# A change to a kernel

A Trainium2 kernel in raw Bass. Each change is traced through the code before it is run; then its result is given, and at the end why.

## The inputs

From the reference program:

~~~python
D_MODEL = 1024
BATCH = 1
SEQ = 1024
DEPTH = 1
DEC_BATCH = 8
DEC_SEQ = 4
PAST_LEN = 2048
PAGE_SIZE = 128
DH = 64
NSA_H = 8
NSA_KVH = 2
NSA_R = NSA_H // NSA_KVH
CMP_L = 32
CMP_S = 16
CMP_HID = 128
SEL_L = 64
SEL_N = 16
WIN = 512
SSD_H = 8
SSD_P = 64
SSD_INNER = SSD_H * SSD_P
SSD_G = 2
SSD_N = 64
SSD_CONV = 4
SSD_CONV_DIM = SSD_INNER + 2 * SSD_G * SSD_N
SSD_CHUNK = 128
DIL_PAIRS = ((128, 1), (512, 4), (2048, 16))
DIL_HG = 4
DIL_H = DIL_HG * len(DIL_PAIRS)
MEM_LEN = 256
MEM_H = 4
MEM_DH = 64
D_FF = 2816
FFN_CONV = 3
Q_BLOCK = 128
EPS = 1e-6
NEG = -1.0e30
FORCE_BONUS = 1.0e4
IN_SIZES = (NSA_H * DH, 6 * NSA_KVH * DH, 3 * NSA_H, SSD_INNER, SSD_CONV_DIM, SSD_H, 3 * DIL_H * DH, 3 * D_MODEL)
IN_COLS = sum(IN_SIZES)
kernel_name = 'hybrid_nsa_ssd_dilated_decoder_step'
~~~

The reference program's inputs, by name, type and shape:

~~~text
x_prompt: float32 [1, 1024, 1024]
x_sample: float32 [8, 4, 1024]
cache_nsa_kv: float32 [1, 160, 128, 4, 2, 64]
cache_nsa_win: float32 [1, 8, 512, 2, 2, 64]
state_ssm: float32 [1, 8, 8, 64, 64]
state_ssd_conv: float32 [1, 8, 3, 768]
cache_dil_w128: float32 [1, 8, 128, 2, 4, 64]
cache_dil_w512: float32 [1, 8, 512, 2, 4, 64]
cache_dil_w2048: float32 [1, 8, 2048, 2, 4, 64]
cache_mem_kv: float32 [1, 8, 256, 2, 4, 64]
state_ffn_conv: float32 [1, 8, 2, 5632]
page_table: int32 [8, 16]
mem_prompt: float32 [1, 256, 1024]
norm_g: float32 [1, 6, 1024]
w_in: float32 [1, 1024, 7968]
nsa_pe: float32 [1, 2, 32, 64]
nsa_cmp_w1: float32 [1, 2, 2048, 128]
nsa_cmp_w2: float32 [1, 2, 128, 64]
ssd_conv_w: float32 [1, 4, 768]
ssd_conv_b: float32 [1, 768]
ssd_dt_bias: float32 [1, 8]
ssd_a_log: float32 [1, 8]
ssd_d: float32 [1, 8]
ssd_norm_g: float32 [1, 512]
w_br_a: float32 [1, 512, 1024]
w_br_b: float32 [1, 512, 1024]
w_br_c: float32 [1, 256, 1024]
w_out: float32 [1, 1024, 1024]
mem_norm_g: float32 [1, 1024]
w_mq: float32 [1, 1024, 256]
w_mkv: float32 [1, 1024, 512]
w_mo: float32 [1, 256, 1024]
ffn_w_up: float32 [1, 1024, 5632]
ffn_conv_w: float32 [1, 3, 5632]
ffn_conv_b: float32 [1, 5632]
ffn_w_down: float32 [1, 2816, 1024]
~~~

## The kernel

This version passes the check below. Parts that the changes do not touch are left out, as marked.

~~~python
from contextlib import ExitStack
import numpy as np
import concourse.bass as bass
from concourse import mybir
F32 = mybir.dt.float32
I32 = mybir.dt.int32
ALU = mybir.AluOpType
ACT = mybir.ActivationFunctionType
AX = mybir.AxisListType
P = 128
D = 1024
DK = D // P
SEQ = 1024
PT = SEQ // P
DB, DT = 8, 4
NS = DB * DT
TOK = SEQ + NS
TILES = [(t * P, P) for t in range(PT)] + [(SEQ, NS)]
PAST = 2048
# ... lines 20 to 22 left out
NSA_H, KVH, NSA_R = 8, 2, 4
CMP_L, CMP_S, HID = 32, 16, 128
SEL_L, SEL_N = 64, 16
WIN = 512
SH, SP, SG, SN = 8, 64, 2, 64
# ... lines 28 to 31 left out
DG = 4
DILH = DG * len(DIL)
MEM = 256
# ... lines 35 to 40 left out
NCMP_P = (SEQ - CMP_L) // CMP_S + 1
NSEL = -(-(PAST + DT) // SEL_L)
C_Q = 0
# ... lines 44 to 67 left out
    def ps(self, name, shape):
        return self.stack.enter_context(self.nc.psum_tensor(f"{self.name}_{name}", shape, F32))
# ... lines 70 to 81 left out
class Lane:
    def __init__(self, steps, pe=None, act=None, dve=None, pool=None, sp=None):
        self.steps = steps
        self.pe, self.act, self.dve, self.pool, self.sp = pe, act, dve, pool, sp
def together(nc, *plan):
    order = sorted((start + (k + 0.5) * length / lane.steps, i)
                   for i, (lane, start, length) in enumerate(plan) for k in range(lane.steps))
    def turns(eng, programs, early=False):
        own = [program(eng) if program else iter(()) for program in programs]
        if early:
            for program in own:
                next(program, None)
        for _, i in order:
            next(own[i], None)
        done = object()
        while own:
            own = [program for program in own if next(program, done) is not done]
    with nc.Block() as block:
        @block.tensor
        def _(pe):
            turns(pe, [lane.pe for lane, _, _ in plan])
        @block.scalar
        def _(act):
            turns(act, [lane.act for lane, _, _ in plan])
        @block.vector
        def _(dve):
            turns(dve, [lane.dve for lane, _, _ in plan])
        @block.gpsimd
        def _(pool):
            clear(nc, pool)
            turns(pool, [lane.pool for lane, _, _ in plan], True)
        @block.sync
        def _(sp):
            turns(sp, [lane.sp for lane, _, _ in plan], True)
class Dense:
    RING = 4
    def __init__(self, nc, st, u_T, ins, proj, graw, parts):
        self.u_T, self.proj, self.graw, self.parts = u_T, proj, graw, parts
        self.third = TOK // 3
        self.w = st.sb("w", [P, 2, max(DK * (n if kind == "proj" else 2 * P) for kind, _, n in parts)])
        self.ob = st.sb("ob", [P, self.RING, max(n if kind == "proj" else self.third for kind, _, n in parts)])
        self.ps = [st.ps(f"ps{i}", [P, 512]) for i in range(2)]
        self.w_in = [st.sem("w0_in"), st.sem("w1_in")]
        self.product = st.sem("product")
        self.copied = [st.sem("copied_even"), st.sem("copied_odd")]
# ... lines 127 to 129 left out
        own = [[(i, j) for j in range(9 if kind == "proj" else 6)] for i, (kind, _, _) in enumerate(parts)]
# ... lines 131 to 137 left out
        for i, (kind, _, _) in enumerate(parts):
# ... lines 139 to 141 left out
    def view(self, i):
        kind, _, n = self.parts[i]
        if kind == "proj":
            return self.w[:, i % 2, 0:DK * n].rearrange("p (k n) -> p k n", n=n)
        return self.w[:, i % 2, 0:DK * 2 * P].rearrange("p (k b n) -> p k b n", b=2, n=P)
    def chunk(self, u):
        i, j = self.units[u]
        kind, _, n = self.parts[i]
# ... lines 150 to 152 left out
        kind, _, n = self.parts[i]
# ... lines 154 to 160 left out
    def load(self, sp, i):
        kind, a, n = self.parts[i]
        if kind == "proj":
            sp.dma_start(self.view(i), self.w_k[:, :, a:a + n]).then_inc(self.w_in[i % 2], 16)
        else:
            for x in range(2):
                m, b = divmod(a + x, 3)
                sp.dma_start(self.view(i)[:, :, x, :], self.w_gate[:, :, b, m * P:(m + 1) * P]).then_inc(self.w_in[i % 2], 16)
    def store(self, sp, u):
        i, j = self.units[u]
        kind, a, n = self.parts[i]
        rows, cols = self.shape(u)
        sp.wait_ge(self.copied[u % 2], u // 2 + 1)
        if self.chunk(u):
            wide_ones = 4 if n % 4 == 0 else 3
            out = self.proj[SEQ:TOK, a:a + wide_ones * cols].rearrange("t (c j) -> c t j", j=cols)
            sp.dma_start(out, self.ob[0:wide_ones * NS, u % self.RING, 0:cols]).then_inc(self.stored[u % self.RING], 16)
            if n % 4:
                sp.dma_start(self.proj[SEQ:TOK, a + 3 * cols:a + n],
                             self.ob[3 * NS:P, u % self.RING, 0:n - 3 * cols]).then_inc(self.stored[u % self.RING], 16)
        elif kind == "proj":
            r0 = TILES[j][0]
            sp.dma_start(self.proj[r0:r0 + rows, a:a + n], self.ob[0:rows, u % self.RING, 0:n]).then_inc(self.stored[u % self.RING], 16)
        else:
            x, c = divmod(j, 3)
            m, b = divmod(a + x, 3)
            sp.dma_start(self.graw[b, m * P:(m + 1) * P, c * self.third:(c + 1) * self.third],
                         self.ob[:, u % self.RING, 0:self.third]).then_inc(self.stored[u % self.RING], 16)
    def written(self, sp, n_units):
        for s in range(self.RING):
            sp.wait_ge(self.stored[s], self.stored_by(s, n_units))
    def lane(self, n_units, on_act=(0,), ready=None, settle=True, follows=False, followed=False):
        lo, hi = self.taken, self.taken + n_units
        self.taken = hi
        parts, third, ring = self.parts, self.third, self.RING
        def pe_program(pe):
            for u in range(lo, hi):
                i, j = self.units[u]
                kind, a, n = parts[i]
                rows, cols = self.shape(u)
                if j == 0:
                    pe.wait_ge(self.w_in[i % 2], self.landed[i])
                if ready is not None and i <= 1:
                    pe.wait_ge(ready, 2 * (j + 1))
                if u >= 2:
                    pe.wait_ge(self.copied[u % 2], u // 2)
                for k in range(DK):
                    if self.chunk(u):
                        for c in range(4):
                            c0, c1 = c * cols, min((c + 1) * cols, n)
                            mm = pe.matmul(self.ps[u % 2][c * NS:(c + 1) * NS, 0:c1 - c0], self.u_T[:, k, SEQ:TOK],
                                           self.view(i)[:, k, c0:c1], start=(k == 0), stop=(k == DK - 1))
                    elif kind == "proj":
                        r0 = TILES[j][0]
                        mm = pe.matmul(self.ps[u % 2][0:rows, 0:cols], self.u_T[:, k, r0:r0 + rows], self.view(i)[:, k, :],
                                       start=(k == 0), stop=(k == DK - 1))
                    else:
                        x, c = divmod(j, 3)
                        mm = pe.matmul(self.ps[u % 2][:, 0:cols], self.view(i)[:, k, x, :], self.u_T[:, k, c * third:(c + 1) * third],
                                       start=(k == 0), stop=(k == DK - 1))
                    if k < DK - 1:
                        yield
                mm.then_inc(self.product, 1)
                yield
        def copy_out(eng, copy, sides):
            for u in range(lo, hi):
                for _ in range(DK - 1):
                    yield
                if u % 2 in sides:
                    rows, cols = self.shape(u)
                    eng.wait_ge(self.product, u + 1)
                    if u >= ring:
                        eng.wait_ge(self.stored[u % ring], self.stored_by(u % ring, u))
                    narrow = self.chunk(u) and 4 * cols - parts[self.units[u][0]][2]
                    if narrow:
                        copy(self.ob[3 * NS:P, u % ring, 0:cols - narrow], self.ps[u % 2][3 * NS:P, 0:cols - narrow])
                        rows = 3 * NS
                    copy(self.ob[0:rows, u % ring, 0:cols], self.ps[u % 2][0:rows, 0:cols]).then_inc(self.copied[u % 2], 1)
                yield
        def act_program(act):
            return copy_out(act, act.copy, on_act)
        def dve_program(dve):
            return copy_out(dve, dve.tensor_copy, [side for side in range(2) if side not in on_act])
        def sp_program(sp):
# ... lines 245 to 247 left out
            elif not follows:
                self.written(sp, lo)
            yield
            for u in range(lo, hi):
                for i in range(2, len(parts)):
                    if u in self.loaded_from[i]:
                        sp.wait_ge(self.product, self.over[i - 2])
                        self.load(sp, i)
                if u > lo or follows:
                    self.store(sp, u - 1)
                for _ in range(DK):
                    yield
            if not followed:
                self.store(sp, hi - 1)
            if settle:
                yield
                self.written(sp, hi)
        return Lane(DK * n_units, pe_program, act_program, dve_program, None, sp_program)
def front_lanes(nc, st, ins, outs, u_T, x_rows, ident, ident_in, copied):
    RING = 4
    cols = 2 * DG * DH
    tiles = [(r0, m, x_rows(t), u_T, 0) for t, (r0, m) in enumerate(TILES)]
    n, own = len(tiles), len(tiles) + MEM // P
    xt = st.sb("x", [P, RING, D])
# ... lines 272 to 276 left out
    w = st.sb("w", [P, DK, cols])
    rows = junk[:, :].rearrange("p (t c) -> p t c", c=cols)
    ps = st.ps("ps", [P, 4, P])
# ... lines 280 to 285 left out
    def pe_tiles(pe, ts):
        for t in ts:
            m = tiles[t][1]
            for j in range(2):
                pe.wait_ge(scaled, 2 * t + 2)
                if t or j:
                    pe.wait_ge(copied, 2 * t + j)
# ... lines 293 to 304 left out
    def pe_memory(pe):
        yield from pe_tiles(pe, second)
        pe.wait_ge(w_in, 16)
        pe.wait_ge(copied, 2 * own)
# ... lines 309 to 353 left out
    def dve_tiles(dve, ts):
        for t in ts:
            r0, m, _, out_T, g = tiles[t]
            if t + 1 < own:
                scale(dve, t + 1)
            for j in range(2):
                dve.wait_ge(turned, 2 * t + j + 1)
                dve.tensor_tensor(out_T[:, 4 * j:4 * j + 4, r0:r0 + m], ps[:, :, 0:m],
                                  wide(gcol[:, g, 4 * j:4 * j + 4], m), ALU.mult).then_inc(copied, 1)
# ... lines 363 to 369 left out
    def dve_memory(dve):
        yield from dve_tiles(dve, second)
        for t in range(MEM // P):
# ... lines 373 to 375 left out
            dve.tensor_copy(rows[:, t, :], ps[:, :, :].rearrange("p a b -> p (a b)")[:, 0:cols]).then_inc(kv_copied, 1)
# ... lines 377 to 432 left out
def copies_lane(moves, moved):
    def act_program(act):
        for target, source in moves:
# ... lines 436 to 442 stand in the diff
    CW, CX = SEQ, SEQ + WIN + P
    WP = CX + NCMP_P + 1
    raw = st.sb("raw", [P, 4, 4, P])
    q_T = st.sb("q_T", [P, NSA_R, SEQ])
# ... lines 447 to 449 left out
    vcs = st.sb("vcs", [NCMP_P, P])
# ... lines 451 to 454 left out
    probs = st.sb("probs", [P, 3, KVH, WP])
    probs_T = st.sb("probs_T", [P, 4, 4, P])
    tops = st.sb("tops", [P, 3, KVH, 6])
    neg = st.sb("neg", [P, 3, KVH, 3])
# ... lines 459 to 467 stand in the diff
    topped, shifted, exped, inverted, weighted = (st.sem(x) for x in ("topped", "shifted", "exped", "inverted", "weighted"))
    turned, pv, out_made = st.sem("turned"), st.sem("pv"), st.sem("out_made")
    copied = [st.sem("copied_act"), st.sem("copied_dve")]
# ... lines 471 to 475 left out
    def units(i):
# ... lines 477 to 484 left out
        for part in sorted(sel + win + [("cmp", 0, n_cmp(i), TX + 8 * (PT - 1 - i), CX, 4)], key=lambda x: x[1] - x[2]):
            m = part[2] - part[1]
            for unit in out:
                col, last = unit[-1]
                at = col + last[2] - last[1]
# ... lines 490 to 492 left out
            else:
                out.append([(0, part)])
        return out
    def width_of(i, br):
        return (n_cmp(i), (i + 1) * P, min(i + 1, WIN // P + 1) * P)[br]
# ... lines 498 to 502 left out
        both = sel + win
# ... lines 504 to 506 left out
        unit0.append(unit0[-1] + len(units(i)))
        group0.append(group0[-1] + len(blocks(i)))
    def n_units(s):
# ... lines 510 to 525 stand in the diff
    raw_count = [sum(16 * (1 if preps[x][0] == "k" else KVH) for x in range(p % 4, p + 1, 4)) for p in range(len(preps))]
    def pe_program(pe):
        def turn(group, parts):
            if group >= 2:
                pe.wait_ge(copied[group % 2], group // 2)
            for at, src in enumerate(parts):
                mm = pe.transpose(T[group % 2][0:src.shape[1], at, :], src, ident[:, :])
            mm.then_inc(turned, 1)
        def score(s, j):
# ... lines 535 to 548 stand in the diff
            if j == 0:
                pe.wait_ge(weighted, 6 * (s + 1))
            group = group0[s] + j
            turn(group, [probs[:, s % 3, g, c:c + m] for c, m, _, _ in blocks(steps[s][1])[j] for g in range(KVH)])
        def values(s, j):
            group, last = group0[s] + j, n_groups(s) - 1
            pe.wait_ge(copied[group % 2], group // 2 + 1)
            if j == 0 and s >= 2:
                pe.wait_ge(out_made, s - 1)
            pairs = blocks(steps[s][1])[j]
            for at, (c, m, b, t) in enumerate(pairs):
                for g in range(KVH):
# ... lines 561 to 567 stand in the diff
            turn(p, [raw[:, p % 4, t, :] for t in range(4)])
            yield
        for side in range(2):
            pe.wait_ge(copied[side], len(preps) // 2)
        pe.wait_ge(kv_in, 16 * 4)
        for s in range(2):
# ... lines 574 to 592 stand in the diff
        if group % 2 == 0:
            eng.copy(out, src).then_inc(copied[0], 1)
        else:
            eng.tensor_copy(out, src).then_inc(copied[1], 1)
    def copy_preps(eng, side):
        for group, (_, _, _, out) in enumerate(preps):
# ... lines 599 to 601 left out
    def copy_probs(eng, s, j, side):
        group = group0[s] + j
        if group % 2 == side:
            pairs = blocks(steps[s][1])[j]
            m, w = pairs[0][1], 2 * len(pairs)
            if group >= group0[0] + 4:
# ... lines 608 to 617 stand in the diff
        act.wait_ge(gate_in, 16)
        act.activation(eg[:, :, :], eg[:, :, :], ACT.Exp, scale=-1.0).then_inc(gate_exped, 1)
        yield from copy_preps(act, 0)
        for br in range(3):
            exp(0, br)
        yield
        yield
        def take_out(s):
            r, i = steps[s]
# ... lines 627 to 643 stand in the diff
            r, i = steps[s]
            u = unit0[s] + j
            if i == 0 and j == 0:
                dve.wait_ge(tables, 2 * (r + 1))
            if j == 0 and s >= 3:
                dve.wait_ge(turned, group0[s - 2])
            parts = units(i)[j]
# ... lines 651 to 657 stand in the diff
        def shift(s):
            i = steps[s][1]
            t = tops[:, s % 3, :, :]
            for g in range(KVH):
                dve.wait_ge(biased[g], unit0[s + 1])
            if i >= 4:
                dve.tensor_tensor(t[:, :, 0:4:2], t[:, :, 0:4:2], t[:, :, 1:4:2], ALU.max).then_inc(topped, 1)
                dve.wait_ge(topped, sum(x >= 4 for _, x in steps[0:s + 1]))
            dve.tensor_scalar(neg[:, s % 3, :, 1:3], t[:, :, 0:4:2], -1.0e20, -(DH ** -0.5), ALU.max, ALU.mult)
            dve.tensor_scalar(neg[:, s % 3, :, 0:1], t[:, :, 4:5], -1.0e20, -(DH ** -0.5), ALU.max, ALU.mult).then_inc(shifted, 1)
        def weight(s):
            r, i = steps[s]
            dve.wait_ge(exped, 6 * (s + 1))
            gate = eg[:, i, :].rearrange("p (g x) -> p g x", g=KVH)[:, :, 3 * r:3 * r + 3]
            dve.scalar_tensor_tensor(rs[:, s % 3], sums[:, s % 3], 1.0e-30, gate, ALU.max, ALU.mult).then_inc(inverted, 1)
            dve.wait_ge(inverted, 2 * s + 1)
            dve.reciprocal(rs[:, s % 3], rs[:, s % 3]).then_inc(inverted, 1)
            dve.wait_ge(inverted, 2 * s + 2)
            for br in range(3):
                for g in range(KVH):
                    x = probs[:, s % 3, g, first_col[br]:first_col[br] + width_of(i, br)]
                    dve.tensor_scalar(x, x, rs[:, s % 3, g, br:br + 1], None, ALU.mult).then_inc(weighted, 1)
# ... lines 680 to 683 left out
        for s in range(2):
            for j in range(n_units(s)):
                bias(s, j)
            shift(s)
            if s == 0:
# ... lines 689 to 704 stand in the diff
                h = g * NSA_R + r
                pool.tensor_scalar(scaled[:, r % 2, g, :], tab[:, :], slopes[:, h:h + 1], None, ALU.mult).then_inc(tables, 1)
        pool.wait_ge(tab_in, 32)
# ... lines 708 to 710 left out
        for _ in range(len(preps) + 2):
            yield
        for s in range(n):
            r, i = steps[s]
            if i == 0 and 1 <= r < NSA_R - 1:
# ... lines 716 to 722 stand in the diff
    def sp_program(sp):
        def load_raw(p):
            kind, x, a, _ = preps[p]
# ... lines 726 to 739 left out
        sp.dma_start(kc[:, :], kc_T[DB, :, 0:NCMP_P]).then_inc(kv_in, 16)
        sp.dma_start(vcs[:, :], vc[DB, 0:NCMP_P, :]).then_inc(kv_in, 16)
        yield
        for p in range(len(preps)):
            if 1 <= p and p + 3 < len(preps):
# ... lines 745 to 747 left out
        yield
        for s in range(n):
            r, i = steps[s]
# ... lines 751 to 762 stand in the diff
    TW = 3 * P
    raw = st.sb("raw", [P, 2, PT, P])
    q_T = st.sb("q_T", [P, 2, SEQ])
# ... lines 766 to 770 left out
    probs = st.sb("probs", [P, 4, 2, 2 * P])
# ... lines 772 to 775 left out
    S = [st.ps(f"S{h}", [P, 2, 2 * P]) for h in range(2)]
    T = [st.ps(f"T{i}", [P, 4, P]) for i in range(2)]
    O = st.ps("O", [P, 2, P])
    raw_in, v_in, tab_in = st.sem("raw_in"), [st.sem("v0_in"), st.sem("v1_in")], st.sem("tab_in")
    scores, biased = st.sem("scores"), [st.sem("biased0"), st.sem("biased1")]
    shifted, exped, turned, pv, out_made = (st.sem(x) for x in ("shifted", "exped", "turned", "pv", "out_made"))
    copied = [st.sem("copied_act"), st.sem("copied_dve")]
# ... lines 783 to 813 left out
    preps = [(which, a) for which in range(2) for a in range(0, PT, 4)]
# ... lines 815 to 818 left out
    pairs = [(s, s + 1) for s in range(0, n_steps, 2)]
# ... lines 820 to 827 left out
    def pe_program(pe):
        def turn(group, parts):
            if group >= 2:
                pe.wait_ge(copied[group % 2], group // 2)
# ... lines 832 to 839 left out
        def score(s):
            n, t = divmod(s, PT)
            if t == 0:
                for x in range(NP - 2, NP):
                    group = prep_group[n, x]
                    pe.wait_ge(copied[group % 2], group // 2 + 1)
            keys = key_tiles(s)
            for h in range(2):
                d = slice(h * DH, (h + 1) * DH)
                if s >= 2:
                    pe.wait_ge(biased[h], s - s % 2)
# ... lines 851 to 853 left out
        def turn_probs(s):
            pe.wait_ge(exped, 2 * (s + 1))
            turn(turn_group[s], [probs[:, s % 4, h, e * P:(e + 1) * P] for e in range(len(key_tiles(s))) for h in range(2)])
        def values(s):
            n, t = divmod(s, PT)
            group, keys = turn_group[s], key_tiles(s)
            if t == 0:
                pe.wait_ge(v_in[n % 2], v_total[n])
            pe.wait_ge(copied[group % 2], group // 2 + 1)
            if s >= 2:
                pe.wait_ge(out_made, s - s % 2)
            for e, tile in enumerate(keys):
                for h in range(2):
                    d = slice(h * DH, (h + 1) * DH)
                    mm = pe.matmul(O[d, s % 2, :], v[:, n % 2, tile, d], probs_T[:, s % 4, 2 * e + h, :],
                                   start=(e == 0), stop=(e == len(keys) - 1))
            mm.then_inc(pv, 1)
# ... lines 871 to 894 left out
    def copy_group(eng, group, out_, src):
        eng.wait_ge(turned, group + 1)
        if group % 2 == 0:
            eng.copy(out_, src).then_inc(copied[0], 1)
        else:
            eng.tensor_copy(out_, src).then_inc(copied[1], 1)
# ... lines 901 to 905 left out
    def copy_probs(eng, s, side):
        group, w = turn_group[s], 2 * len(key_tiles(s))
        if group % 2 == side:
            if s >= 4:
                eng.wait_ge(pv, s - 3)
            copy_group(eng, group, probs_T[:, s % 4, 0:w, :], T[side][:, 0:w, :])
    def act_program(act):
        def exp(s):
            n, t = divmod(s, PT)
            act.wait_ge(shifted, s // 2 + 1)
            for h in range(2):
                x = probs[:, s % 4, h, 0:len(key_tiles(s)) * P]
                act.activation(x, x, ACT.Exp, scale=DH ** -0.5, bias=stat[:, n % 2, t, h:h + 1],
                               accum_out=stat[:, n % 2, t, 2 + h:3 + h]).then_inc(exped, 1)
# ... lines 920 to 937 left out
    def dve_program(dve):
        def bias(s):
            n, t = divmod(s, PT)
            if t == 0:
                dve.wait_ge(tables, 2 * (n + 1))
                if n >= 2:
                    dve.wait_ge(stored, stored_total[n - 2])
            if s >= 4:
                dve.wait_ge(turned, turn_group[s - 4] + 1)
            dve.wait_ge(scores, s - s % 2 + 2)
            keys = len(key_tiles(s))
            cols = slice(0, 2 * P) if keys == 2 else slice(2 * P, TW)
            for h in range(2):
                dve.tensor_tensor_reduce(probs[:, s % 4, h, 0:keys * P], S[h][:, s % 2, 0:keys * P],
                                         scaled[:, 2 * (n % 2) + h, cols], 1.0, -3.0e38, ALU.add, ALU.max,
                                         tops[:, s % 2, h:h + 1]).then_inc(biased[h], 1)
        def shift(a, b):
            n, t = divmod(a, PT)
            for h in range(2):
                dve.wait_ge(biased[h], b + 1)
            dve.tensor_scalar(stat[:, n % 2, t:t + 2, 0:2], tops[:, :, :], -1.0e20, -(DH ** -0.5), ALU.max, ALU.mult).then_inc(shifted, 1)
# ... lines 959 to 961 left out
        def take_out(s):
            n, t = divmod(s, PT)
            dve.wait_ge(pv, s - s % 2 + 2)
            dve.tensor_copy(in_tokens(n, t), tile_like(n, O[:, s % 2, :])).then_inc(out_made, 1)
# ... lines 966 to 988 left out
    def pool_program(pool):
# ... lines 990 to 998 left out
        for _ in range(NP + 1):
            yield
        for a, _ in pairs:
# ... lines 1002 to 1008 left out
    def sp_program(sp):
# ... lines 1010 to 1032 left out
        for _ in range(NP + 1):
            yield
        for s, _ in pairs:
# ... lines 1036 to 1054 left out
def compress_lane(nc, st, ins, proj, kc_T, vc, ident, written):
    assert (NCMP + 1) * CMP_S <= PAST and CMP_L == 2 * CMP_S
    LP = CMP_S // 2
    cols = 2 * KVH * DH
    per_page = PAGE // CMP_S
    rows = st.sb("rows", [P, 2, CMP_S, cols])
# ... lines 1061 to 1066 left out
    bias = st.sb("bias", [P, 2])
# ... lines 1068 to 1072 left out
    T = [st.ps(f"T{i}", [P, 4, P]) for i in range(2)]
    H = [st.ps(f"H{i}", [P, KVH, P]) for i in range(2)]
    both = st.ps("O", [P, 2, P])
    O = [both[:, s, :] for s in range(2)]
# ... lines 1077 to 1079 left out
    copied = [st.sem("copied_act"), st.sem("copied_dve")]
# ... lines 1081 to 1083 left out
    setup, biased, bias_made = st.sem("setup"), st.sem("biased"), st.sem("bias_made")
    seqs = DB + 1
    SUB = 7
# ... lines 1087 to 1094 left out
    def sp_program(sp):
# ... lines 1096 to 1111 left out
        for n in range(seqs):
            for i in range(SUB):
# ... lines 1114 to 1116 left out
                part = (i + SUB - 2) % SUB
# ... lines 1118 to 1124 left out
    def pool_program(pool):
# ... lines 1126 to 1154 left out
    def pe_program(pe):
# ... lines 1156 to 1158 left out
        for n in range(seqs):
# ... lines 1160 to 1174 left out
            for s in range(2):
# ... lines 1176 to 1179 left out
                for l in range(2 * LP):
                    j, lp = divmod(l, LP)
                    r0 = s * KVH * LP + lp
# ... lines 1183 to 1217 left out
    def act_program(act):
        yield
        for n in range(seqs):
            m, blocks = size(n)
            yield from copy_groups(act, n, 0)
            for s in range(2):
# ... lines 1224 to 1228 left out
                act.activation(gate[:, s, :, 0:blocks], H[s][:, :, 0:blocks], ACT.Sigmoid,
                               bias=bias[:, s:s + 1]).then_inc(gated, 1)
# ... lines 1231 to 1238 left out
    def dve_program(dve):
# ... lines 1240 to 1264 left out
def ssd(nc, ins, outs, proj, y_b, ident, beside):
# ... lines 1266 to 1269 left out
    with Stage(nc, "ssd") as st:
# ... lines 1271 to 1310 left out
        R = [st.ps(f"R{i}", [P, NH2, P]) for i in range(2)]
# ... lines 1312 to 1318 left out
        def col(name, c=None):
# ... lines 1320 to 1758 left out
        last = Lane(DB + 2, last_pe, last_act, last_dve, None, last_sp)
        together(nc, *beside, (setup, 0.085, 0.085), (front, 0.145, 0.675), (scan, 0.22, 0.675), (last, 0.9, 0.08))
def nsa_sample_lane(nc, st, ins, proj, kc_T, vc, o_cmp, o_sel, o_win, ident):
    NB, BS = 2, DB // 2
    RS = KVH * NSA_R * DT
# ... lines 1764 to 1775 left out
    vcs = st.sb("vcs", [P, BS, P])
# ... lines 1777 to 1789 left out
    T = [st.ps(f"T{i}", [P, 4, P]) for i in range(2)]
    S = [st.ps(f"S{i}", [P, 512]) for i in range(2)]
    I = st.ps("I", [P, P])
    O = st.ps("O", [P, 3, P])
# ... lines 1794 to 1797 left out
    turned, scores, biased = st.sem("turned"), st.sem("scores"), st.sem("biased")
    copied = [st.sem("copied_even"), st.sem("copied_odd")]
# ... lines 1800 to 1808 left out
    NSTEP = 3 + 4 + 1 + 2 * (SEL_N // 8) + 1 + 2 + 1
# ... lines 1810 to 1819 left out
        for br, o in enumerate((o_cmp, o_win, o_sel)):
# ... lines 1821 to 1849 left out
        rows = proj[t0:t0 + BS * DT, C_KV + 2 * P:C_KV + 6 * P].rearrange("x (i s c) -> x i s c", i=2, s=2)
# ... lines 1851 to 1865 left out
        for _ in range(LEAD):
# ... lines 1867 to 1934 left out
    def copy(dve, g, pairs):
        dve.wait_ge(turned, g + 1)
        for out_, src in pairs:
            mm = dve.tensor_copy(out_, src)
        mm.then_inc(copied[g % 2], 1)
    def turned_into(g, k):
        bank = T[g % 2]
# ... lines 1942 to 1952 left out
        def exp(b, br):
            lo, hi = branch[br]
            act.wait_ge(shifted, b * 3 + br + 1)
            act.activation(sc[:, lo:hi], sc[:, lo:hi], ACT.Exp, bias=stat[:, 1, br:br + 1], scale=DH ** -0.5,
                           accum_out=stat[:, 2, br:br + 1]).then_inc(exped, 1)
# ... lines 1958 to 1972 left out
        for _ in range(LEAD):
# ... lines 1974 to 1993 left out
        for _ in range(LEAD):
# ... lines 1995 to 2008 left out
            def bias(u):
                dve.wait_ge(scores, b * len(units) + u + 1)
                for c, m, dst in units[u]:
                    dve.tensor_tensor(sc[:, dst:dst + m], S[u % 2][:, c:c + m], tab[:, dst:dst + m], ALU.add).then_inc(biased, 1)
            def shift(br, done):
                lo, hi = branch[br]
                dve.wait_ge(biased, b * adds + done)
                link(dve.tensor_reduce(stat[:, 0, br:br + 1], sc[:, lo:hi], AX.X, ALU.max))
                dve.tensor_scalar(stat[:, 1, br:br + 1], stat[:, 0, br:br + 1], -(DH ** -0.5), None, ALU.mult).then_inc(shifted, 1)
# ... lines 2018 to 2109 left out
def dil_sample_lanes(nc, st, ins, proj, o_dil, od_s, ident):
    NG, HD, R = len(DIL), DG * DH, 3
# ... lines 2112 to 2135 left out
    bank = st.ps("T", [P, 4, P])
    T, O = bank[:, 0:3, :], bank[:, :, :].rearrange("p a c -> p (a c)")
# ... lines 2138 to 2280 left out
        at = [0]
# ... lines 2282 to 2384 left out
    third, half = TOK // 3, SEQ // 2
# ... lines 2386 to 2402 left out
        part = st.sb("part", [P, 2, 2, third])
# ... lines 2404 to 2410 left out
        turned, copied = st.sem("turned"), st.sem("copied")
# ... lines 2412 to 2589 left out
def project_down(nc, lhs_T, weight, gain_row, x_rows, out_rows, ident, rows_out):
    KH, HALF, C, PAIRS = FFK // 2, D // 2, D // 4, PT // 2
# ... lines 2592 to 2597 left out
    def after(m, p=PAIRS - 1):
# ... lines 2599 to 2830 left out
def ffn_up(nc, ins, outs, u_T, g_T, w, w_in, taps, ident, moved, rows_out):
    quarter, half = TOK // 4, TOK // 2
    KH = DK // 2
# ... lines 2834 to 2840 left out
    NB = DFF // P
    cut = SEQ - 3 * quarter
# ... lines 2843 to 2851 left out
    with Stage(nc, "ffn") as st:
        S = st.sb("S", [P, 3, KH, P])
        T = st.sb("T", [P, 3, KH, half])
# ... lines 2855 to 2859 left out
        last = st.sb("last", [P, 2, NB, tail])
        ps = [st.ps(f"ps{i}", [P, 512]) for i in range(RING)]
        st_ps = st.ps("st_ps", [P, 2, DB * pad])
        ready = st.sem("ready")
# ... lines 2864 to 2877 left out
        def bank(p, x):
            return ps[ORDER.index((p, x)) % RING]
# ... lines 2880 to 3120 left out
def tail(nc, ins, g_T, u_T, up_w, up_in, w_out_in, keys_in, x_first, mem_kv, x_rows, x2, gain_cols, gain_rows, ident):
    HD, MT, RING, C = DG * DH, MEM // P, 5, D // 4
    SCALE = DH ** -0.5
    mix_T, w_out, SLOT = g_T[:, 0:DK, :], g_T[:, DK:2 * DK, 0:D], 2 * DK
    with Stage(nc, "tail") as st:
# ... lines 3126 to 3138 left out
        probs = st.sb("probs", [P, DG, MEM])
        probs_T = st.sb("probs_T", [P, DG * MT, P])
        q_T = st.sb("q_T", [P, 2, 2, P])
# ... lines 3142 to 3153 left out
        S = [st.ps(f"S{i}", [P, 512]) for i in range(2)]
# ... lines 3155 to 3597 left out
        def c_dve(dve):
            for t in range(PT):
# ... lines 3600 to 3612 left out
                dve.tensor_tensor(probs[:, :, :], probs[:, :, :], wide(stat[:, 3, :], MEM), ALU.mult).then_inc(normed, 1)
# ... lines 3614 to 3619 left out
        def c_act(act):
            for t in range(PT):
# ... lines 3622 to 3636 left out
                act.copy(probs_T[:, 4:8, :], T_c[:, :, :]).then_inc(copied_c, 1)
# ... lines 3638 to 3641 left out
                act.copy(o_T[:, t % 2], T_c[:, 0:2, :]).then_inc(copied_c, 1)
# ... lines 3643 to 3743 left out
def decoder_step(nc, ins, outs):
# ... lines 3745 to 3748 left out
    proj = scratch("proj", [TOK, C_MG])
    kc_T, vc = scratch("kc_T", [DB + 1, P, P]), scratch("vc", [DB + 1, P, P])
# ... lines 3751 to 3755 left out
    ident = const.sb("ident", [P, P])
# ... lines 3757 to 3761 left out
    def x_rows(t):
        r0, m = TILES[t]
# ... lines 3764 to 3770 left out
    def y_rows(t):
        r0, m = TILES[t]
# ... lines 3773 to 3775 left out
    oa_T = scratch("oa_T", [NSA_R, P, SEQ])
# ... lines 3777 to 3779 left out
    with Stage(nc, "mixer") as part:
        u_T = part.sb("u_T", [P, DK, TOK])
# ... lines 3782 to 3785 left out
        with Stage(nc, "d") as d_st:
            dense = Dense(nc, d_st, u_T, ins, proj, graw, parts)
            with Stage(nc, "front") as own_f, Stage(nc, "cmp") as own:
                normed = own_f.sem("normed")
                norm, memory = front_lanes(nc, own_f, ins, outs, u_T, x_rows, ident, ident_in, normed)
                together(nc, (norm, 0, 0.16), (dense.lane(18, ready=normed, settle=False, followed=True), 0.015, 0.225), (dense.lane(18, follows=True), 0.24, 0.66),
                         (compress_lane(nc, own, ins, proj, kc_T, vc, ident, lambda sp: dense.written(sp, 27)), 0.09, 0.91),
                         (memory, 0.25, 0.3))
            with Stage(nc, "nsas") as own:
                together(nc, (dense.lane(72, (), settle=False), 0, 1),
                         (nsa_sample_lane(nc, own, ins, proj, kc_T, vc, o_cmp, o_sel, o_win, ident), 0.01, 0.97))
            with Stage(nc, "dilp") as own, Stage(nc, "dils") as own_s:
                prompt = dil_prompt_lane(nc, own, ins, proj, o_dil, od_T, ident)
                scores, values = dil_sample_lanes(nc, own_s, ins, proj, o_dil, od_s, ident)
                together(nc, (dense.lane(36, settle=False), 0, 1), (prompt, 0.08, 0.9),
# ... lines 3801 to 3807 stand in the diff
        g_T = part.sb("g_T", [P, FFK, TOK])
        taps = part.sb("taps", [P, 4, 2 * (DFF // P)])
        w_out_in = [nc.alloc_semaphore(f"w_out_in{i}") for i in range(4)]
# ... lines 3811 to 3816 left out
        def early_keys(eng):
            for b in range(DB):
                at = b % 2 * MEM * 2
                raw = g_T[:, 2 * DK + 1 + b // 2, at:at + MEM * 2].rearrange("p (t c) -> p t c", c=DG * DH)
# ... lines 3821 to 3825 left out
        with Stage(nc, "up") as inner:
            u_T = inner.sb("u_T", [P, DK, TOK])
# ... lines 3828 to 3838 left out
def constants():
# ... lines 3840 to 3846 left out
    own = p - np.arange(P)[None]
# ... lines 3848 to 3850 left out
        both = banded(p + P - np.arange(2 * P)[None], reach)
# ... lines 3852 to 3874 left out
    last = (PAST + t) // SEL_L
    assert (blk * SEL_L <= PAST).all()
    forced = FORCE * ((blk == 0) | (blk == last) | (blk == last - 1))
    _, t, h = (a.reshape(-1, 1) for a in np.indices((DB, DT, DG)))
# ... lines 3879 to 3907 left out
    arrays, ins, outs = {}, {}, {}
# ... lines 3909 to 3911 left out
        ins[name] = nc.dram_tensor(name, a.shape, mybir.dt.from_np(a.dtype), kind="ExternalInput").ap()
# ... lines 3913 to 3917 left out
~~~

## The check

Each version is built for the chip and then run in the instruction-level simulator with its race detector on. The run must end, and the outputs must be finite and agree with the reference within bounds. A version can fail by a data race, a semaphore race, a deadlock, NaN or inf, wrong values, a read of memory that it has not written, or a refusal by the build. The simulator fills memory that was never written with NaN and refuses most reads of bytes that still belong to an earlier tile.

## Change 1, to the kernel above

~~~diff
--- before.py
+++ after.py
@@ -436,7 +436,7 @@
             act.dma_start(target, source).then_inc(moved, 16)
             yield
     return Lane(len(moves), act=act_program)
-def nsa_prompt_lane(nc, st, ins, proj, kc_T, vc, oa_T, ident):
+def nsa_prompt_lane(nc, st, ins, proj, kc_T, vc, oa_T, ident, dense):
     assert SEQ // SEL_L <= SEL_N and KVH == 2
     TC, TX = SEQ, SEQ + P
     WT = TX + NCMP_P
@@ -459,9 +459,9 @@
     sums = st.sb("sums", [P, 3, KVH, 3])
     rs = st.sb("rs", [P, 3, KVH, 3])
     oa = st.sb("oa", [P, NSA_R, SEQ])
-    S = [st.ps(f"S{g}", [P, 512]) for g in range(KVH)]
+    S = [[st.ps(f"S{x}{g}", [P, 512]) for g in range(KVH)] for x in range(2)]
     T = [st.ps(f"T{i}", [P, 4, P]) for i in range(2)]
-    O = [st.ps(f"O{i}", [P, P]) for i in range(2)]
+    O = [dense.ps[i][:, dense.third:dense.third + P] for i in range(2)]
     raw_in, kv_in, tab_in = [st.sem(f"raw{i}_in") for i in range(4)], st.sem("kv_in"), st.sem("tab_in")
     gate_in, gate_exped, gate_made = st.sem("gate_in"), st.sem("gate_exped"), st.sem("gate_made")
     scores, biased = st.sem("scores"), [st.sem("biased0"), st.sem("biased1")]
@@ -510,16 +510,14 @@
         return len(units(steps[s][1])) if s < n else 0
     def n_groups(s):
         return len(blocks(steps[s][1]))
-    def sections(s):
-        return max(n_units(s + 2), n_pairs(s), 3)
-    def n_pairs(s):
-        return (n_groups(s) + 1) // 2
-    def whole_at(s, j):
-        if j == 0 and s >= 1 and n_pairs(s - 1) == sections(s - 1):
-            return s - 1
-        return s if j == n_pairs(s) else None
-    def pair_of(s, j):
-        return range(2 * j, min(2 * j + 2, n_groups(s)))
+    def half_of(count, x):
+        cut = -(-count // 2)
+        return range(cut) if x == 0 else range(cut, count)
+    def groups_of(s, x, y):
+        part = half_of(n_groups(s), x)
+        return part[0:2] if y == 0 else part[2:]
+    def units_of(s, x):
+        return half_of(n_units(s), x)
     preps = [("k", b, a, k_T[:, b, a * P:(a + 4) * P]) for b in range(2) for a in range(0, PT, 4)]
     preps += [("q", r, a, q_T[:, r, a * P:(a + 4) * P]) for r in range(NSA_R) for a in range(0, PT, 4)]
     assert len(preps) == group0[0]
@@ -535,14 +533,14 @@
             r, i = steps[s]
             u = unit0[s] + j
             for g in range(KVH):
-                if u >= 1:
-                    pe.wait_ge(biased[g], u)
+                if u >= 2:
+                    pe.wait_ge(biased[g], u - 1)
             parts = units(i)[j]
             for at, (col, (kind, a, b, _, _, _)) in enumerate(parts):
                 for g in range(KVH):
                     d = slice(g * DH, (g + 1) * DH)
                     keys = kc[d, a:b] if kind == "cmp" else k_T[d, 0 if kind == "sel" else 1, a:b]
-                    mm = pe.matmul(S[g][:, col:col + b - a], q_T[d, r, i * P:(i + 1) * P], keys, start=True, stop=True)
+                    mm = pe.matmul(S[u % 2][g][:, col:col + b - a], q_T[d, r, i * P:(i + 1) * P], keys, start=True, stop=True)
                     if at == len(parts) - 1:
                         mm.then_inc(scores, 1)
         def turn_probs(s, j):
@@ -561,7 +559,7 @@
                     d = slice(g * DH, (g + 1) * DH)
                     mm = pe.matmul(O[s % 2][d, :], vcs[0:m, d] if b is None else v[:, b, t, d],
                                    probs_T[0:m, group % 4, 2 * at + g, :],
-                                   start=(j == 0 and at == 0), stop=(j == last and at == len(pairs) - 1))
+                                   start=(j == 0 and at == 0), stop=(j == last and at == len(pairs) - 1), skip_group_check=True)
             mm.then_inc(pv, 1)
         for p in range(len(preps)):
             pe.wait_ge(raw_in[p % 4], raw_count[p])
@@ -574,19 +572,18 @@
             for j in range(n_units(s)):
                 score(s, j)
             yield
-        before = []
         for s in range(n):
-            for j in range(sections(s)):
-                for x in pair_of(s, j):
-                    turn_probs(s, x)
-                if j < n_units(s + 2):
+            for x in range(2):
+                for j in groups_of(s, x, 0):
+                    turn_probs(s, j)
+                yield
+                for j in groups_of(s, x, 1):
+                    turn_probs(s, j)
+                for j in units_of(s + 2, x):
                     score(s + 2, j)
-                for x in before:
-                    values(*x)
-                before = [(s, x) for x in pair_of(s, j)]
-                yield
-        for x in before:
-            values(*x)
+                for j in half_of(n_groups(s), x):
+                    values(s, j)
+                yield
         yield
     def copy_group(eng, group, out, src):
         eng.wait_ge(turned, group + 1)
@@ -608,10 +605,10 @@
                 eng.wait_ge(pv, group - group0[0] - 3)
             copy_group(eng, group, probs_T[0:m, group % 4, 0:w, :], T[side][0:m, 0:w, :])
     def act_program(act):
-        def exp(s, br):
+        def exp(s, br, heads=range(KVH)):
             i = steps[s][1]
             act.wait_ge(shifted, s + 1)
-            for g in range(KVH):
+            for g in heads:
                 x = probs[:, s % 3, g, first_col[br]:first_col[br] + width_of(i, br)]
                 act.activation(x, x, ACT.Exp, scale=DH ** -0.5, bias=neg[:, s % 3, g, br:br + 1],
                                accum_out=sums[:, s % 3, g, br:br + 1]).then_inc(exped, 1)
@@ -627,17 +624,21 @@
             act.wait_ge(pv, group0[s + 1] - group0[0])
             act.copy(oa[:, r, i * P:(i + 1) * P], O[s % 2][:, :]).then_inc(out_made, 1)
         for s in range(n):
-            for j in range(sections(s)):
-                for x in pair_of(s, j):
-                    copy_probs(act, s, x, 0)
-                if s + 1 < n and j < 2:
-                    for br in ((1,), (2, 0))[j]:
-                        exp(s + 1, br)
-                if whole_at(s, j) is not None:
-                    take_out(whole_at(s, j))
-                yield
-        if n_pairs(n - 1) == sections(n - 1):
-            take_out(n - 1)
+            for x in range(2):
+                for y in range(2):
+                    for j in groups_of(s, x, y):
+                        copy_probs(act, s, j, 0)
+                    if s >= 1 and x == 0 and y == 0:
+                        take_out(s - 1)
+                    if s + 1 < n and x == 0:
+                        if y == 0:
+                            exp(s + 1, 1, (0,))
+                        else:
+                            exp(s + 1, 1, (1,))
+                            exp(s + 1, 2)
+                            exp(s + 1, 0)
+                    yield
+        take_out(n - 1)
         yield
     def dve_program(dve):
         def bias(s, j):
@@ -651,7 +652,7 @@
             for g in range(KVH):
                 dve.wait_ge(scores, 2 * u + g + 1)
                 for at, (col, (kind, a, b, c0, p0, top)) in enumerate(parts):
-                    mm = dve.tensor_tensor_reduce(probs[:, s % 3, g, p0:p0 + b - a], S[g][:, col:col + b - a],
+                    mm = dve.tensor_tensor_reduce(probs[:, s % 3, g, p0:p0 + b - a], S[u % 2][g][:, col:col + b - a],
                                                   scaled[:, r % 2, g, c0:c0 + b - a], 1.0, -3.0e38, ALU.add, ALU.max,
                                                   tops[:, s % 3, g, top:top + 1])
                 mm.then_inc(biased[g], 1)
@@ -689,16 +690,18 @@
                 weight(0)
             yield
         for s in range(n):
-            for j in range(sections(s)):
-                for x in pair_of(s, j):
-                    copy_probs(dve, s, x, 1)
-                if j == sections(s) - 1 and s + 1 < n:
-                    weight(s + 1)
-                if j < n_units(s + 2):
-                    bias(s + 2, j)
-                    if j == n_units(s + 2) - 1:
-                        shift(s + 2)
-                yield
+            for x in range(2):
+                for y in range(2):
+                    for j in groups_of(s, x, y):
+                        copy_probs(dve, s, j, 1)
+                    if x == 1 and y == 0 and s + 1 < n:
+                        weight(s + 1)
+                    if y == 1:
+                        for j in units_of(s + 2, x):
+                            bias(s + 2, j)
+                        if x == 1 and s + 2 < n:
+                            shift(s + 2)
+                    yield
     def pool_program(pool):
         def scale(r):
             for g in range(KVH):
@@ -716,7 +719,7 @@
                 for g in range(KVH):
                     pool.wait_ge(biased[g], unit0[s])
                 scale(r + 1)
-            for _ in range(sections(s)):
+            for _ in range(4):
                 yield
     def tok(c0, m):
         return proj[0:SEQ, c0:c0 + m].rearrange("(t p) c -> p t c", p=P)
@@ -751,12 +754,12 @@
             if i == 1 and r >= 1:
                 sp.wait_ge(out_made, PT * r)
                 sp.dma_start(oa_T[r - 1], oa[:, r - 1, :]).then_inc(stored, 16)
-            for _ in range(sections(s)):
+            for _ in range(4):
                 yield
         sp.wait_ge(out_made, n)
         sp.dma_start(oa_T[NSA_R - 1], oa[:, NSA_R - 1, :]).then_inc(stored, 16)
         sp.wait_ge(stored, 16 * NSA_R)
-    return Lane(len(preps) + 2 + 1 + sum(sections(s) for s in range(n)), pe_program, act_program, dve_program, pool_program, sp_program)
+    return Lane(len(preps) + 2 + 1 + 4 * n, pe_program, act_program, dve_program, pool_program, sp_program)
 def dil_prompt_lane(nc, st, ins, proj, o_dil, od_T, ident):
     ROUNDS = [(g, pair) for g in (1, 2, 0) for pair in range(2)]
     NR = len(ROUNDS)
@@ -3801,7 +3804,7 @@
                                                   (scores, 0.05, 0.66), (values, 0.3, 0.67))
             ssd(nc, ins, outs, proj, y_b, ident, [(dense.lane(36, settle=False), 0, 1)])
             with Stage(nc, "nsap") as own:
-                together(nc, (dense.lane(36), 0, 1), (nsa_prompt_lane(nc, own, ins, proj, kc_T, vc, oa_T, ident), 0.08, 0.92),
+                together(nc, (dense.lane(36), 0, 1), (nsa_prompt_lane(nc, own, ins, proj, kc_T, vc, oa_T, ident, dense), 0.08, 0.92),
                          (branch_weights_lane(nc, own, proj, o_dil, lse, gates), 0.3, 0.3),
                          (copies_lane(kept + moves, moved), 0, 1))
     with Stage(nc, "feed") as part:
~~~

### Trace

1. Hunks, in order.
 - Signature: `nsa_prompt_lane` gains `dense`.
 - PSUM: `S` grows from 2 banks to 4. `O` changes from two own banks to `dense.ps[i][:, dense.third:dense.third + P]`.
 - `sections`, `n_pairs`, `whole_at` and `pair_of` go; `half_of`, `groups_of` and `units_of` come.
 - `score`: wait relaxed to `biased[g] >= u - 1`; output goes to `S[u % 2][g]`.
 - `values`: adds `skip_group_check=True`.
 - PE loop: four turns per s, with values of the same s in its turns 1 and 3.
 - ACT: `exp` takes `heads`; the loop has four turns, with `take_out(s - 1)` in turn 0.
 - DVE: `bias` reads `S[u % 2][g]`; the loop has four turns.
 - Pool, SP and Lane count: `sections(s)` becomes 4.
 - Caller passes `dense`.

2. Space and shape. third = 1056 // 3 = 352 and 352 + 128 = 480 <= 512, so O lies inside each bank. Banks: dense 2 + S 4 + T 2 = 8, which equals the PSUM. The old count was 2 + 2 + 2 + 2 = 8. This fits if the other lanes of the stage take no PSUM; `branch_weights_lane` is left out.

3. Double-buffered S. Unit u writes bank set u % 2 and waits `biased[g] >= u - 1`, so units 0..u-2 have been read, and u-2 is the previous user of that set. For u = 2 the wait is for 1; for u = 3 it is for 2. DVE reading u-1 is in the other set. DVE waits `scores >= 2u + g + 1`. One increment per g comes from in-order matmuls, so the count identifies the unit. This part is sound.

4. Group coverage. With n_groups 1, half 0 is range(1) and half 1 is empty. With 3, the halves are 0,1 and 2. With 5, half 0 is 0,1,2, where y=0 takes 0,1 and y=1 takes 2. Every group is turned, copied and valued once, in order. PE's `turn` waits for group - 2, whose copy the engines issue in the same or an earlier turn. ACT copies group j before it waits on anything later than j.

5. Could the lanes deadlock? `exp(s+1)` needs `shifted >= s + 2`. DVE did shift(s+1) in turn 3 of s-1, or in the preamble for s = 0. `weight(s+1)` waits `exped >= 6(s+2)`; the exps of s+1 are issued in turns 0 and 1 and the weight in turn 2. exped still gets 2+2+2 per s: one head, then one head, 2 and 2. Probs slots are modulo 3, and bias(s+2) waits on turned for s-1. No cycle is seen here.

6. Now O shares physical banks with Dense. What does `start=True` do there? The Trainium skill's PSUM page says a first_mm matmul clears the written bits over the whole 2 KiB bank in the quadrants it writes. After that, a matmul without the flag overwrites where the bit is clear. `values` writes partitions 0-63 and 64-127, so all four quadrants. Dense gate units write all 128 partitions, and its matmuls yield between k values. The two groups can therefore be open in one bank together.

7. Turn arithmetic. Dense has 36 * 8 = 288 turns, turn m at m + 0.5 in units of 1/288. The NSA lane has 12 + 2 + 1 + 128 = 143 turns, turn k at 23.04 + (k + 0.5) * 1.85287. PE's turns 14+4s .. 17+4s serve s. Earlier dense lanes took 18 + 18 + 72 + 36 + 36 = 180 units, so unit 180 + u' uses bank u' % 2.

8. First trip, s = 0: `values(0, 0)` falls in turn 15, at 51.76. Dense has just issued m = 51, which is u' = 6, k = 3, in bank 0. O[0] is also bank 0. The start of O[0] clears the bits that dense k = 0..3 set, and dense k = 4 with start False then overwrites columns 0:352. Four of the eight contraction parts are lost. `skip_group_check` silences a check at most; it does not alter the bits.

9. Last trip, s = 31: turn 139 is at 281.515, after m = 281 (u' = 35, k = 1, bank 1), and O[1] is bank 1. Dense k = 2 overwrites again. Reverse case, s = 7: the first half is in turn 43 at 103.64, and dense u' = 13 begins at m = 104 with start=True in bank 1 before the second half in turn 45. A nonempty second half then overwrites O's partial sum. The result is wrong on any timing, since PE order is program order.

10. Is bank access ordered between engines? `take_out(s)` on ACT reads O[s % 2] after `pv`. Take s = 12: its last possible values turn is 65, at 144.40, in bank 0. Dense m = 144 follows at 144.5, being u' = 18, k = 0, bank 0. Its wait is `pe.wait_ge(self.copied[u % 2], u // 2)`, met by ACT's copy of u' = 16 in dense turn 135. `take_out(12)` stands in ACT's turn 66, at 146.26, later in ACT's stream.

11. Does another wait order m = 144 and 145 against that read? `values` waits `out_made >= s - 1`, which for s = 12 concerns step 10. After turn 65, PE has only Dense's `copied`, `w_in` at j == 0 and nothing on `out_made` before m = 144. So PE writes dense.ps[0] while ACT may read columns 352:480 of the same bank, on the same partitions. Disjoint columns do not help: the same page gives bank × quadrant as the unit of collision, with wrong reads and an error. An empty second half of s = 12 moves pv earlier but adds no order.

12. Converse direction: `values` has no wait on `dense.copied`, so it does not itself hold O writes off Dense's copy-out. Before the change O had its own banks, so neither wait was needed. If the stage's dense parts are "proj" with n > 352, bytes overlap too; the parts list is left out and nothing rests on it.

13. Weighing. S's doubling and the new turns hold. Two faults stand, both from O in dense.ps: an unordered PE write against an ACT read in one bank (step 11), and cleared accumulation bits (steps 8, 9), certain but visible only when outputs are compared. The race detector acts during the run, so the forecast is that the bank conflict is reported before any values are compared, with wrong values the runner-up.

Verdict before the run: it fails with a data race (chance of passing: 3 in 100).

### Result

The version failed with a data race.

~~~text
PsumBankConflict: PSUM bank conflict (core 0): Activation READ(d_ps1) and the earlier DVE READ(d_ps1) both use PSUM bank 1, partitions 0-31, and nothing orders them: the earlier instruction is DVE instruction #1080 and engine Activation is only synchronized with DVE instructions through #1073.
Prior Instruction I-18827 : DVE TensorCopy wait:S[d_stored3]>=768 out=[dt.float32@d_ob_set+1056:[[1408, 128], [1, 352]]] in=[dt.float32@d_ps1_set:[[512, 128], [1, 352]]]  update:S[d_copied_odd]++1
Current Instruction I-18001 : ACT TensorCopy wait:S[nsap_pv]>=5 out=[dt.float32@nsap_oa_set+128:[[4096, 128], [1, 128]]] in=[dt.float32@d_ps1_set+352:[[512, 128], [1, 128]]]  update:S[nsap_out_made]++1
~~~

## Trying a fix

The current ACT copy reads d_ps1 columns 352:480 into oa+128: it is `take_out(1)`, waiting for nsap_pv >= 5. The prior DVE copy, #1080, reads columns 0:352 into ob+1056, ring slot 3; it fits dense u' = 7, queued at 63.5 against 66.58 for `take_out(1)`. `pv` and `product` order each read after matmuls, not after the other read; ACT knows DVE only through #1073. The line `O = [dense.ps[i]...]` set this off. Steps 8, 9 and 11 name further faults of that line. O therefore needs a bank outside Dense. All eight are taken, so S becomes a ring of three over item 2u + g, and O gets one bank with each step's values waiting for the preceding `take_out`. Waits alone would leave Dense clearing O's bits.

~~~diff
--- before.py
+++ after.py
@@ -460,7 +460,7 @@
     rs = st.sb("rs", [P, 3, KVH, 3])
     oa = st.sb("oa", [P, NSA_R, SEQ])
-    S = [[st.ps(f"S{x}{g}", [P, 512]) for g in range(KVH)] for x in range(2)]
+    S = [st.ps(f"S{x}", [P, 512]) for x in range(3)]
     T = [st.ps(f"T{i}", [P, 4, P]) for i in range(2)]
-    O = [dense.ps[i][:, dense.third:dense.third + P] for i in range(2)]
+    O = [st.ps("O", [P, P])] * 2
     raw_in, kv_in, tab_in = [st.sem(f"raw{i}_in") for i in range(4)], st.sem("kv_in"), st.sem("tab_in")
     gate_in, gate_exped, gate_made = st.sem("gate_in"), st.sem("gate_exped"), st.sem("gate_made")
@@ -534,6 +534,6 @@
             u = unit0[s] + j
             for g in range(KVH):
-                if u >= 2:
-                    pe.wait_ge(biased[g], u - 1)
+                if u >= 2 - g:
+                    pe.wait_ge(biased[1 - g], u - 1 + g)
             parts = units(i)[j]
             for at, (col, (kind, a, b, _, _, _)) in enumerate(parts):
@@ -541,5 +541,5 @@
                     d = slice(g * DH, (g + 1) * DH)
                     keys = kc[d, a:b] if kind == "cmp" else k_T[d, 0 if kind == "sel" else 1, a:b]
-                    mm = pe.matmul(S[u % 2][g][:, col:col + b - a], q_T[d, r, i * P:(i + 1) * P], keys, start=True, stop=True)
+                    mm = pe.matmul(S[(2 * u + g) % 3][:, col:col + b - a], q_T[d, r, i * P:(i + 1) * P], keys, start=True, stop=True)
                     if at == len(parts) - 1:
                         mm.then_inc(scores, 1)
@@ -552,6 +552,6 @@
             group, last = group0[s] + j, n_groups(s) - 1
             pe.wait_ge(copied[group % 2], group // 2 + 1)
-            if j == 0 and s >= 2:
-                pe.wait_ge(out_made, s - 1)
+            if j == 0 and s >= 1:
+                pe.wait_ge(out_made, s)
             pairs = blocks(steps[s][1])[j]
             for at, (c, m, b, t) in enumerate(pairs):
@@ -560,5 +560,5 @@
                     mm = pe.matmul(O[s % 2][d, :], vcs[0:m, d] if b is None else v[:, b, t, d],
                                    probs_T[0:m, group % 4, 2 * at + g, :],
-                                   start=(j == 0 and at == 0), stop=(j == last and at == len(pairs) - 1), skip_group_check=True)
+                                   start=(j == 0 and at == 0), stop=(j == last and at == len(pairs) - 1))
             mm.then_inc(pv, 1)
         for p in range(len(preps)):
@@ -653,5 +653,5 @@
                 dve.wait_ge(scores, 2 * u + g + 1)
                 for at, (col, (kind, a, b, c0, p0, top)) in enumerate(parts):
-                    mm = dve.tensor_tensor_reduce(probs[:, s % 3, g, p0:p0 + b - a], S[u % 2][g][:, col:col + b - a],
+                    mm = dve.tensor_tensor_reduce(probs[:, s % 3, g, p0:p0 + b - a], S[(2 * u + g) % 3][:, col:col + b - a],
                                                   scaled[:, r % 2, g, c0:c0 + b - a], 1.0, -3.0e38, ALU.add, ALU.max,
                                                   tops[:, s % 3, g, top:top + 1])
~~~

Dense shares no bank with O any more, and the total is 2 + 3 + 2 + 1 = 8. Score item 2u + g follows the read of item 2u + g - 3, which belongs to the other head. `take_out(s - 1)` stands one turn before `values(s, 0)`, so the new wait should close no cycle. The remaining risk is a fault of the new four-turn schedule that the early stop hid, or a left-out user of PSUM; both seem unlikely. Chance of passing: 85 in 100.

The patched version passed the check.

The run confirms that the patched order and the eight banks hold in the simulator; the patched version was not run on a chip, and no hunk was tested alone. The first try's "66.58 for `take_out(1)`" is false: ACT's turn 22 is at 64.73. The patch cures the fault. It gives up the fourth `S` bank and the second `O` buffer, so unit u again waits for `biased[0]` >= u. The `dense` argument is now unused.

## Why change 1 failed

The deciding rule is in the message and on the Trainium skill's PSUM page: two engines on one bank × quadrant collide, reads against reads included. A chip is harmed where the accesses overlap in time: error status and wrong reads.

Before the change `O` had banks of its own, which no Dense copy read. With the change, the copy-outs of Dense's even units are still safe against `take_out`, because ACT makes them (`on_act=(0,)`) in its own queue order; those of the odd units, made on DVE, are not.

The trace in hindsight. The forecast was right, but for another pair. Steps 10 and 11 reached the shared bank through a PE write against `take_out(12)`. The message reports a DVE read against `take_out(1)`, which no step examined; step 12 looked only at O's writes against the copy-out. No run showed the PE pair; the printed waits support it.

The deciding steps 8 to 11 hold. Recounted: turns 15, 43, 65, 66 and 139 give 51.76, 103.64, 144.40, 146.26 and 281.515.

No run showed the cleared bits of steps 8 and 9 either. They follow from the PSUM page, and the patched version lacks them, since Dense and `O` no longer share a bank. Step 12's doubt about n > 352 is settled: the row of 1408 in `d_ob_set` is 4 * 352, so no part is wider.

To carry over. When a PSUM tile moves into spare columns of another lane's bank, list every engine that reads or writes that bank, copy-outs included. Each pair of accesses on different engines that share a quadrant of it needs an order, by a wait or by a chain of waits and queue order, reads against reads too. Check also that no `start=True` falls inside the other group's open accumulation in a quadrant that both write.
